# A change to a kernel

A Trainium2 kernel in raw Bass for eight cores. Each change is traced through the code before it is run; then its result is given, and at the end why.

## The inputs

From the reference program:

~~~python
D_MODEL = 1024
BATCH = 32
SEQ = 256
DEPTH = 4
DEC_BATCH = 4
DEC_SEQ = 1024
PAST_LEN = 256
GRID_W = 64
N_HEADS = 16
HEAD_DIM = D_MODEL // N_HEADS
WIN_ROWS_MAX = 8
WIN_COLS = 16
Q_COL_BLOCK = WIN_COLS
K_COL_BLOCK = 2 * WIN_COLS
CONV_WIDTH = 31
D_FF = 4 * D_MODEL
N_MIXERS = 2
N_ATTN = (DEPTH + 1) // 2
N_CONV = DEPTH // 2
RMS_EPS = 1e-6
LN_EPS = 1e-5
kernel_name = "hybrid_natten_conformer_flow_step"
def setup_inputs(seed: int = 0) -> dict:
    key = jax.random.key(seed)
    ks = jax.random.split(key, 21)
    d = D_MODEL
    def nrm(k, shape, s):
        return jax.random.normal(k, shape, jnp.float32) * s
    return {
        "x_prompt": nrm(ks[0], (BATCH, SEQ, d), 1.0),
        "x_sample": nrm(ks[1], (DEC_BATCH, DEC_SEQ, d), 1.0),
        "cache_k": nrm(ks[2], (DEC_BATCH, N_ATTN, PAST_LEN, N_HEADS, HEAD_DIM), 1.0),
        "cache_v": nrm(ks[3], (DEC_BATCH, N_ATTN, PAST_LEN, N_HEADS, HEAD_DIM), 1.0),
        "c": nrm(ks[4], (DEC_BATCH, d), 1.0),
        "c_ctx": nrm(ks[5], (d,), 1.0),
        "norm_g": 1.0 + nrm(ks[6], (DEPTH, 2, d), 0.02),
        "w_ada": nrm(ks[7], (DEPTH, d, 6 * d), 0.5 * d ** -0.5),
        "b_ada": nrm(ks[8], (DEPTH, 6 * d), 0.01),
        "w_qkv": nrm(ks[9], (N_ATTN, d, 3 * d), d ** -0.5),
        "w_o": nrm(ks[10], (N_ATTN, d, d), d ** -0.5),
        "rpb": nrm(ks[11], (N_ATTN, N_HEADS, 2 * WIN_ROWS_MAX - 1, 2 * WIN_COLS - 1), 0.1),
        "w_pw1": nrm(ks[12], (N_CONV, d, 2 * d), d ** -0.5),
        "w_dw": nrm(ks[13], (N_CONV, CONV_WIDTH, d), CONV_WIDTH ** -0.5),
        "b_dw": nrm(ks[14], (N_CONV, d), 0.01),
        "conv_ln_g": 1.0 + nrm(ks[15], (N_CONV, d), 0.02),
        "conv_ln_b": nrm(ks[16], (N_CONV, d), 0.01),
        "w_pw2": nrm(ks[17], (N_CONV, d, d), d ** -0.5),
        "w_up": nrm(ks[18], (DEPTH, d, D_FF), d ** -0.5),
        "w_down": nrm(ks[19], (DEPTH, D_FF, d), D_FF ** -0.5),
        "final_g": 1.0 + nrm(ks[20], (d,), 0.02),
    }
~~~

## The kernel

This version passes the check below. Parts that the changes do not touch are left out, as marked.

~~~python
import contextlib
import numpy as np
import concourse.bass as bass
import concourse.mybir as mybir
from concourse.bass_utils import run_bass_kernel_spmd
F32 = mybir.dt.float32
F32R = mybir.dt.float32r
BF16 = mybir.dt.bfloat16
U8 = mybir.dt.uint8
AF = mybir.ActivationFunctionType
ALU = mybir.AluOpType
D = 1024
TOK = 1536
NT = 3
DEPTH = 4
NEG = -30000.0
SEGP = 286
def piece_plan():
    plan = []
    for l in range(DEPTH):
        for j in range(12):
            plan.append(("ada", l, j))
# ... lines 23 to 40 left out
NPIECE = len(piece_plan())
PLAN = []
def tile_kf(w, f0, nf):
    return np.ascontiguousarray(
        w[:, f0:f0 + nf].reshape(8, 128, nf).transpose(1, 0, 2)).reshape(128, 8 * nf)
def build_wall(inp):
    wall = np.empty((NPIECE, 128, 4096), np.float32)
    for n, (kind, l, j) in enumerate(PLAN):
# ... lines 49 to 73 left out
VOFF = {}
# ... lines 75 to 80 left out
NV = _nv
def fm(v):
    return np.ascontiguousarray(np.asarray(v, np.float32).reshape(8, 128).T)
def row_start(r):
    return int(np.clip(r - 4, 0, 8))
def chunk_rows(c):
    out = []
    for rq in range(16):
        rs = row_start(rq)
        if rs <= 2 * c + 1 and rs + 7 >= 2 * c:
            out.append(rq)
    return out
# ... lines 93 to 135 left out
def build_ctab(inp):
    t = np.zeros((2, 128, 1152), np.float32)
    for i in range(2):
        w = np.asarray(inp["w_dw"][i], np.float32)
        tv = t[i].reshape(4, 32, 32, 9, 4)
        for fi in range(4):
            for d in range(9):
                for fo in range(4):
                    k = 4 * (d - 4) + fi - fo + 15
                    if 0 <= k < 31:
                        tv[fi, :, :, d, fo] = w[k].reshape(32, 32).T
    return t
def build_cst():
    m = np.zeros((128, 32), np.float32)
    p = np.arange(128)
    m[p, p % 32] = 1.0
    return m
NG, NTAU, PW, NWT = 32, 384, 432, 8
SMB, SQB = 6, 7
LNB = {0: (4, 5), 1: (SMB, SQB), 2: (4, 5)}
class Plan:
    def __init__(self):
        self.todo = {"pe": [], "act": [], "dve": [], "pool": [], "sp": []}
        self.count = {}
        self.at = {}
        self.freed = [None] * 8
        self.held = set()
        self.next_bank = 0
        self.n = {}
        self.loads = 0
        self.pieces = 0
        self.place = {}
        self.late = []
        self.later = []
        self.unfinished = []
    def add(self, engine, signal, kind, key, *more, by=1):
        self.todo[engine].append((kind, key) + more)
        self.count[signal] = self.count.get(signal, 0) + by
        self.at[(kind,) + key] = (signal, self.count[signal])
        return self.at[(kind,) + key]
    def turn(self, name):
        k = self.n.get(name, 0)
        self.n[name] = k + 1
        return k
    def bank(self, lo=0, hi=8):
        for _ in range(9):
            i = self.next_bank
            if i < lo or i >= hi:
                i = lo
            self.next_bank = i + 1
            if i not in self.held:
                return i, self.freed[i]
        assert False
    def load_piece(self, place, emptied=None):
        n = self.loads
        if n < NPIECE:
            self.loads += 1
            self.place[n] = place
            self.add("pool", f"ring{place}", "load", (n,), place, emptied, by=16)
    def take_piece(self, kind, l, j):
        n = self.pieces
        self.pieces += 1
        PLAN.append((kind, l, j))
        return n
    def drop_piece(self, n):
        self.load_piece(self.place[n], ("products", self.count["products"]))
    def tick(self, rate=1):
        for it in self.late:
            it[0] -= 1
        while self.late and self.late[0][0] <= 0:
            self.late.pop(0)[1]()
        for _ in range(rate):
            if self.later:
                self.later.pop(0)[1]()
    def flush(self):
        while self.late:
            self.late.pop(0)[1]()
        while self.later:
            self.later.pop(0)[1]()
    def want_normed(self, t):
        while any(it[1] == t for it in self.unfinished):
            if any(it[0] == t for it in self.later):
                self.later.pop(0)[1]()
            else:
                self.late.pop(0)[1]()
def slot_of(t):
    return 0 if t < 2 else 1
# ... lines 223 to 236 left out
def make_plan():
    p = Plan()
    at = p.at
# ... lines 240 to 248 left out
    def ada_piece(lo=0, hi=8):
        if not ada:
            return
        l, j = ada.pop(0)
        b, freed = p.bank(lo, hi)
        n = p.take_piece("ada", l, j)
        p.add("pe", "products", "ada", (l, j), n, b, freed)
        p.drop_piece(n)
        p.freed[b] = p.add("dve", "mods", "mods", (l, j), b)
        if j in (3, 9):
            p.add("dve", "mods", "coef", (l, j // 6))
    def norm_begin(l, k, banks=(5, 6, 7)):
        p.flush()
        nid = (l, k)
        for t in range(NT):
            p.unfinished.append((nid, t))
        p.held.update(banks)
        return {"nid": nid, "banks": banks, "cnt": [0] * NT}
    def norm_chunk(ctx, c, t, source, lag=3, over=None):
        l, k = ctx["nid"]
        s = p.turn("sq")
        p.add("act", "squares", "sq", (l, k, c, t), s, source, over)
        p.n["sq_slot", s] = ("nsum", l, k, c, t)
        p.late.append([lag, lambda: norm_sum(ctx, c, t, s)])
    def norm_sum(ctx, c, t, s):
        l, k = ctx["nid"]
        b = ctx["banks"][t]
        n = ctx["cnt"][t]
        ctx["cnt"][t] += 1
        p.add("pe", "products", "nsum", (l, k, c, t), s, b, n, p.freed[b] if n == 0 else None)
        if n == 7:
            m = p.turn("rstd")
            p.add("act", "rstd", "nln", (l, k, t), b, m)
            p.add("act", "rstd", "rstd", (l, k, t), b, m)
            p.n["rstd_slot", m] = ("rstd", l, k, t)
            for cc in range(8):
                p.later.append((t, lambda cc=cc: norm_out(ctx, cc, t)))
    def norm_out(ctx, c, t):
# ... lines 287 to 289 left out
        done = p.add("dve", "norm_mul", "nmul", (l, k, c, t), b, m)
# ... lines 291 to 296 left out
            p.add("act", "normed", "normed", (l, k, c, t), m, None)
        if c == 7:
            p.freed[b] = done
            p.held.discard(b)
            p.unfinished.remove((ctx["nid"], t))
    def dense(what, l, j, fc, t, n, ready):
        b, freed = p.bank()
        p.add("pe", "products", "dense", (what, l, j, fc, t), n, b, freed, ready)
        return b
    def residual(what, l, j, fc, t, fch, g0, b, ctx, lag):
        prod = ("oprod", l, fch, t) if what == "o" else ("dense", what, l, j, fc, t)
        p.freed[b] = p.add("dve", "resid", "resid", (what, l, j // 4 if what == "down" else 0, fch, t), prod, b, g0)
        if ctx is not None:
            norm_chunk(ctx, fch, t, p.freed[b], lag)
    def mlp(l, order):
# ... lines 312 to 342 left out
        for t in range(NT):
            for j in (6, 7):
                for fc in range(2):
                    b = dense("down", l, j, fc, t, last[j - 6], at["hid", l, 7, 3, t])
                    residual("down", l, j, fc, t, (j % 4) * 2 + fc, 40, b, ctx, 2)
                    p.tick(8)
        for n in last:
            p.drop_piece(n)
    def attention_tables(l):
        i = l // 2
        ended = ("products", p.count.get("products", 0)) if l else None
        p.add("pool", "ld_tab0", "tab", (i, 0), ended, by=16)
        p.add("pool", "ld_ck", "ck", (i,), by=16)
        p.add("pool", "ld_cv", "cv", (i,), by=16)
        p.add("pool", "ld_tab1", "tab", (i, 1), None, by=16)
    def attention(l, arriving=None):
# ... lines 359 to 367 left out
        def group(kind, key, n, ready, lo, hi, evac):
            state = {}
            def part(k0, k1):
                if k0 == 0:
                    state["b"], state["freed"] = p.bank(lo, hi)
                job = (n, state["b"], state["freed"], ready, k0, k1)
                if k1 < 8:
                    p.todo["pe"].append((kind, key) + job)
                else:
                    p.add("pe", "products", kind, key, *job)
                    evac(state["b"])
            return part
        def proj(m, hp, t, lo=0, hi=8):
            def evac(b):
                prod = ("proj", i, m, hp, t)
                if m == 0:
                    p.freed[b] = p.add("dve", "q_out", "q_out", (i, hp, t), prod, b)
                else:
                    s = p.turn("stage")
                    p.freed[b] = p.add("dve", "staged", "staged", (s,), prod, b)
                    p.add("pool", "kv_cast", "k_out", (i, hp, t), s)
                    p.n["stage_slot", s] = ("k_out", i, hp, t)
                    p.add("sp", f"kv{s % 4}", "kv_store", (s,), (i, hp, t), None, by=16)
            return group("proj", (i, m, hp, t), pieces["qk", hp // 2], ("normed", l, 0), lo, hi, evac)
        def vprod(j, blk, lo=0, hi=8):
            def evac(b):
                s = p.turn("stage")
                p.freed[b] = p.add("dve", "staged", "staged", (s,), ("vprod", i, j, blk), b)
                p.add("pool", "kv_cast", "v_out", (i, j, blk), s)
                p.n["stage_slot", s] = ("v_out", i, j, blk)
                p.add("sp", f"kv{s % 4}", "kv_store", (s,), None, (i, blk, j), by=16)
            return group("vprod", (i, j, blk), pieces["v", j], ("normed", l, 0), lo, hi, evac)
        def oprod(fch, t, lo=0, hi=8, ctx=None):
            def evac(b):
                residual("o", l, fch // 4, fch % 4, t, fch, 16, b, ctx, 2)
                if ctx is None:
                    stored = [at["kv_store", p.n["stage"] - 1 - m] for m in range(4)]
                    p.add("act", "squares", "sq_early", (l, fch), at["resid", "o", l, 0, fch, t], stored)
                    at["sq", l, 1, fch, t] = at["sq_early", l, fch]
            return group("oprod", (l, fch, t), pieces["o", fch // 4], at["att_out", i, 7, 4 * t // 2 + 1], lo, hi, evac)
        def whole(part):
            part(0, 8)
            p.tick(8)
        for t in range(NT):
            p.want_normed(t)
            parts = [proj(0, 0, t), proj(1, 0, t)]
# ... lines 414 to 419 left out
                        norm_chunk(arriving, c, t + 1, at["x", t + 1], 2)
                whole(part)
        p.drop_piece(pieces["v", 0])
        p.held.update(range(6))
        def ada_now():
            if ("ada", 0) in pieces and pieces["adas"]:
                n, la, ja = pieces["adas"].pop(0)
                b, freed = p.bank(6, 8)
                p.add("pe", "products", "ada", (la, ja), n, b, freed)
                p.drop_piece(n)
                p.freed[b] = p.add("dve", "mods", "mods", (la, ja), b)
                if ja in (3, 9):
                    p.add("dve", "mods", "coef", (la, ja // 6))
# ... lines 433 to 445 left out
        def scores(k):
            st = steps[k]
            b = 2 * (k % 2)
            p.add("pe", "products", "scores", (i, k), st, b, (p.freed[b], p.freed[b + 1]))
            if st["kind"] == "own":
                st["z"] = p.turn("z")
                for e in range(len(st["ent"])):
                    p.freed[b] = p.add("dve", "biased", "biased", (i, k, e), st, b, st["z"])
        def probs(k):
            st = steps[k]
            b = 2 * (k % 2)
            if st["kind"] == "own":
                p.add("act", "probs", "probs", (i, k), st, b, st["z"])
                p.n["z_slot", st["z"]] = ("probs", i, k)
            else:
                p.freed[b] = p.add("act", "probs", "probs", (i, k), st, b, None)
            p.freed[b + 1] = p.freed[b]
        def values(k):
            st = steps[k]
            p.add("pe", "products", "pv", (i, k), st, p.freed[st["bank"]] if st["first"] else None)
        def sums(k):
            st = steps[k]
            key = (i, st["hp"], st["blk"])
            if ("recip_at", st["bank"]) in p.n:
                p.n[("recip_before",) + key] = p.n["recip_at", st["bank"]]
            p.n["recip_at", st["bank"]] = ("att_out",) + key
            p.add("act", "recip", "sumln", key, k, st)
            p.add("act", "recip", "recip", (i, st["hp"], st["blk"]), st)
        def finish(k):
            st = steps[k]
            p.freed[st["bank"]] = p.add("dve", "att_out", "att_out", (i, st["hp"], st["blk"]), st)
# ... lines 477 to 547 left out
        for fch in range(8):
            p.late.append([2, lambda fch=fch: norm_sum(ctx, fch, 2, None)])
        for t in (0, 1):
            for fch in range(8):
                oprod(fch, t, 0, 8, ctx)(0, 8)
                p.tick(8)
        for j in range(2):
            p.drop_piece(pieces["o", j])
    def conv(l):
# ... lines 557 to 564 left out
        def build_w():
            g = built[0]
            if g < NG:
                built[0] += 1
                p.add("dve", "conv_w", "conv_w", (i, g), at.get(("conv", i, (g - NWT) // 4, 3)))
        def stats(ch):
            p.add("pe", "products", "cstat", (i, ch), [p.freed[SMB], p.freed[SQB]] if ch == 0 else [])
        def conv_chunk(ch):
            for f in range(4):
                b, freed = p.bank()
                p.add("pe", "products", "conv", (i, ch, f), b, freed)
                if f == 2 and sums:
                    stats(sums.pop(0))
                p.freed[b] = p.add("act", "conv_out", "conv_out", (i, ch, f), b)
                if f == 3:
                    p.add("dve", "conv_cp", "conv_cp", (i, ch))
                    p.add("act", "conv_sq", "conv_sq", (i, ch))
            sums.append(ch)
        for j in range(4):
            n = p.take_piece("pw1", l, j)
            for t in range(NT):
                p.want_normed(t)
                for fc in (0, 2, 1, 3):
# ... lines 588 to 593 left out
                        a = gbank[fc - 2]
                        p.freed[a] = p.add("dve", "glu", "glu", (i, j, fc - 2, t), s, a)
                        p.n["sig_slot", s] = ("glu", i, j, fc - 2, t)
                    p.tick(8)
                    if (j, t) >= (1, 0) and built[0] < 8 * j:
                        build_w()
            p.held.update((SMB, SQB))
            p.drop_piece(n)
            for side in range(2):
                p.add("dve", "halo", "halo", (i, j, side))
# ... lines 604 to 612 left out
        for _ in range(4):
            build_w()
        conv_chunk(6)
        conv_chunk(7)
        stats(sums.pop(0))
        p.add("act", "ln_stat", "lnmean", (i,))
        p.freed[SMB] = at["lnmean", i]
        p.add("act", "ln_stat", "lnmsq", (i,))
        p.freed[SQB] = p.add("dve", "ln_var", "lnvar", (i,))
        p.add("act", "ln_stat", "lnln", (i,))
        p.add("act", "ln_stat", "lnrstd", (i,))
        def ln_bcast(t):
            pm, pq = LNB[t]
            p.add("pe", "products", "lnb", (i, t, 0), pm, p.freed[pm])
            p.add("pe", "products", "lnb", (i, t, 1), pq, p.freed[pq])
            p.freed[pm] = p.add("act", "ln_copy", "ln_copy", (i, t, 0), pm)
            p.freed[pq] = p.add("act", "ln_copy", "ln_copy", (i, t, 1), pq)
        def ln_chunk(t, ch):
            engine = "pool" if ch in (2, 5, 7) else "dve"
            m = p.turn("ln_" + engine)
            p.add(engine, "ln_" + engine, "lnsub", (i, t, ch), m)
            p.add(engine, "ln_" + engine, "lnmul", (i, t, ch), m)
            p.add("act", "ln_out", "ln_out", (i, t, ch), m, engine)
            p.n["ln_slot", engine, m] = ("ln_out", i, t, ch)
        ns = [p.take_piece("pw2", l, j) for j in range(2)]
        ctx = norm_begin(l, 1, banks=(7, 6, 5))
        p.held.difference_update((5, 6))
        out_bank = {}
        def product(t, fch):
            out_bank[t, fch] = dense("pw2", l, fch // 4, fch % 4, t, ns[fch // 4], None)
        def gate(t, *chunks):
            for fch in chunks:
                b = out_bank[t, fch]
                done = ("pw2k", i, 7, fch) if t == 0 and fch < 4 else ("dense", "pw2", l, fch // 4, fch % 4, t)
                p.freed[b] = p.add("dve", "resid", "resid", ("pw2", l, 0, fch, t), done, b, 16)
                norm_chunk(ctx, fch, t, p.freed[b], 99)
        def sum_two():
            for _ in range(2):
                p.late.pop(0)[1]()
        ln_bcast(0)
        for ch in range(3):
            ln_chunk(0, ch)
        ln_bcast(1)
        ln_bcast(2)
        for ch in range(3, 8):
            ln_chunk(0, ch)
        for ch in range(8):
            ln_chunk(1, ch)
# ... lines 661 to 665 left out
        for fch in (4, 5, 6):
            product(0, fch)
        gate(0, 0, 1, 2, 3)
        product(0, 7)
        gate(0, 4, 5, 6, 7)
        for ch in range(8):
            ln_chunk(2, ch)
        for fch in range(7):
            product(1, fch)
            if 1 <= fch <= 4:
                sum_two()
        gate(1, 0)
        product(1, 7)
        gate(1, 1, 2, 3, 4, 5, 6, 7)
        p.want_normed(0)
        p.held.add(6)
        for fch in range(6):
# ... lines 683 to 691 left out
        for c, it in enumerate(p.late):
# ... lines 693 to 722 left out
class Waits:
    def __init__(self, engine, sems):
        self.engine, self.sems, self.seen = engine, sems, {}
    def wait_ge(self, name, value):
        if self.seen.get(name, 0) < value:
            self.seen[name] = value
            self.engine.wait_ge(self.sems[name], value)
def build_program():
    nc = bass.Bass("TRN2", target_bir_lowering=False)
    xT_d = nc.dram_tensor("xT", [D, TOK], F32, kind="ExternalInput").ap()
    wall_d = nc.dram_tensor("wall", [NPIECE, 128, 4096], F32, kind="ExternalInput").ap()
    vec_d = nc.dram_tensor("vecs", [128, NV], F32, kind="ExternalInput").ap()
    tab_d = nc.dram_tensor("tabs", [2, 8, 128, 2944], F32, kind="ExternalInput").ap()
    ckT_d = nc.dram_tensor("ckT", [2, D, 256], F32, kind="ExternalInput").ap()
    cv_d = nc.dram_tensor("cv", [2, 256, D], F32, kind="ExternalInput").ap()
    ct_d = nc.dram_tensor("ctab", [2, 128, 1152], F32, kind="ExternalInput").ap()
    cs_d = nc.dram_tensor("cst", [128, 32], F32, kind="ExternalInput").ap()
    yT_d = nc.dram_tensor("yT", [D, TOK], F32, kind="ExternalOutput").ap()
    kT_d = nc.dram_tensor("kTo", [2, D, TOK], F32, kind="ExternalOutput").ap()
    vo_d = nc.dram_tensor("vo", [2, TOK, D], F32, kind="ExternalOutput").ap()
    xT = nc.alloc_sbuf_tensor("xTs", [128, 8, TOK], F32)
    hT = nc.alloc_sbuf_tensor("hTs", [128, 8, TOK], BF16)
    vecs = nc.alloc_sbuf_tensor("vecs_s", [128, NV], F32)
    mods = [nc.alloc_sbuf_tensor(f"mod{n}", [128, 48, 2], F32) for n in range(2)]
    coefs = [nc.alloc_sbuf_tensor(f"coef{n}", [128, 2, 8, 2], F32) for n in range(2)]
    scond = nc.alloc_sbuf_tensor("scond", [128, 8, 2], BF16)
    cst = nc.alloc_sbuf_tensor("cst_s", [128, 32], BF16)
    wr = nc.alloc_sbuf_tensor("wr", [128, 1152], BF16)
    ones_b = nc.alloc_sbuf_tensor("onesb", [128, 128], BF16)
    sel = nc.alloc_sbuf_tensor("sel", [128, 128], F32)
    ring = [nc.alloc_sbuf_tensor(f"ring{i}", [128, 4096], BF16) for i in range(3)]
    big = nc.alloc_sbuf_tensor("big", [128, 77824], U8)
    scr = nc.alloc_sbuf_tensor("scr", [128, 30208], U8)
    psum = nc.alloc_psum_tensor("ps", [128, 4096], F32)
    ps = [psum[:, 512 * i:512 * i + 512] for i in range(8)]
    def cut(region, off, nbytes, dtype):
        return region[:, off:off + nbytes].bitcast(dtype)
    def V(name, n=1, j=0):
        o = VOFF[name] + j
        return vecs[:, o:o + n]
    def xs(c, t):
        return xT[:, c, t * 512:(t + 1) * 512]
    sq = [cut(scr, 1024 * n, 1024, BF16) for n in range(6)]
    nrstd = [cut(scr, 6144 + 2048 * n, 2048, F32) for n in range(2)]
    ntmp = [cut(scr, 10240 + 2048 * n, 2048, F32) for n in range(3)]
    nstg = [cut(scr, 16384 + 2048 * n, 2048, F32) for n in range(4)]
    hid = cut(big, 0, 16 * TOK * 2, BF16).rearrange("p (c t) -> p c t", c=16)
# ... lines 770 to 775 left out
    sq_early = [cut(big, 61440 + 1024 * n, 1024, BF16) for n in range(8)]
# ... lines 777 to 790 left out
    lnt = {"dve": [cut(big, tail + 2048 * n, 2048, F32) for n in range(2)],
           "pool": [cut(big, tail + 4096 + 2048 * n, 2048, F32) for n in range(2)]}
    lmean = cut(big, tail + 8192, 2048, F32)
    lrstd = cut(big, tail + 10240, 2048, F32)
    lcp = [cut(big, tail + 12288 + 2048 * n, 2048, F32) for n in range(6)]
    plan = make_plan()
    at, slot, place = plan.at, plan.n, plan.place
    n96 = 32 * NT
    def tensor_program(e, sems):
        w = Waits(e, sems)
        for job in plan.todo["pe"]:
            kind, key = job[0], job[1]
            if kind == "dense":
# ... lines 804 to 817 left out
                for kc in range(nk):
                    ins = e.matmul(ps[b], lhsT=wv[:, kc, fc * fw:(fc + 1) * fw],
                                   rhs=src[:, kc, t * 512:(t + 1) * 512],
                                   start=(kc == 0), stop=(kc == nk - 1))
                ins.then_inc(sems["products"], 1)
            elif kind == "ada":
                n, b, freed = job[2:]
# ... lines 825 to 828 left out
                for fc in range(4):
                    for kc in range(8):
                        ins = e.matmul(ps[b][:, fc * 2:fc * 2 + 2],
                                       lhsT=ring[place[n]][:, kc * 512 + fc * 128:kc * 512 + fc * 128 + 128],
                                       rhs=scond[:, kc, :], start=(kc == 0), stop=(kc == 7))
                ins.then_inc(sems["products"], 1)
            elif kind == "nsum":
                s, b, n, freed = job[2:]
                w.wait_ge(*at[("sq",) + key])
                w.wait_ge(*at["sel",])
                if freed:
                    w.wait_ge(*freed)
                squares = sq[s % 6] if s is not None else sq_early[key[2]]
                e.matmul(ps[b], lhsT=ones_b[:, :], rhs=squares[:, :],
                         start=(n == 0), stop=(n == 7)).then_inc(sems["products"], 1)
            elif kind in ("proj", "vprod", "oprod"):
                n, b, freed, ready, k0, k1 = job[2:]
# ... lines 846 to 868 left out
                if k1 == 8:
                    ins.then_inc(sems["products"], 1)
            elif kind == "scores":
                i, _ = key
# ... lines 873 to 902 left out
                ins.then_inc(sems["products"], 1)
            elif kind == "pv":
# ... lines 905 to 913 left out
                for ent in st["ent"]:
# ... lines 915 to 930 left out
                    for par in range(2):
                        ins = e.matmul(ps[b][64 * par:64 * par + 64, 256 + c0:256 + c0 + n],
                                       lhsT=ones_b[:, 0:64], rhs=pt[:, par, o:o + n], start=False, stop=True,
                                       skip_group_check=True)
                ins.then_inc(sems["products"], 1)
            elif kind == "conv":
                i, ch, f = key
# ... lines 938 to 945 left out
                for d in ds:
                    for q in range(4):
                        o = (d * 4 + f) * 32
                        ins = e.matmul(ps[b][32 * q:32 * q + 32, 0:NTAU],
                                       lhsT=wt[(4 * ch + q) % NWT][:, o:o + 32],
                                       rhs=s4[:, 4 * cl + q, :, d:d + 64],
                                       start=(d == ds[0]), stop=(d == ds[-1]))
                ins.then_inc(sems["products"], 1)
            elif kind == "cstat":
                i, ch = key
# ... lines 956 to 960 left out
                for half, b in ((0, SMB), (1, SQB)):
                    src = sqc[:, half * 1536:(half + 1) * 1536]
                    for t in range(NT):
                        ins = e.matmul(ps[b][32 * t:32 * t + 32, :], lhsT=ones_b[:, 0:32],
                                       rhs=src[:, t * 512:(t + 1) * 512],
                                       start=(ch == 0), stop=(ch == 7), skip_group_check=True)
                ins.then_inc(sems["products"], 1)
            elif kind == "lnb":
                i, t, which = key
                b, freed = job[2:]
                w.wait_ge(*at["lnrstd", i])
                if freed:
                    w.wait_ge(*freed)
                src = lrstd if which else lmean
                e.matmul(ps[b], lhsT=sel[32 * t:32 * t + 32, :], rhs=src[32 * t:32 * t + 32, :],
                         start=True, stop=True).then_inc(sems["products"], 1)
            elif kind == "pw2k":
                i, kc, fch = key
# ... lines 979 to 983 left out
                e.matmul(ps[fch][:, :], lhsT=ring[place[n]][:, kc * 512 + fch * 128:kc * 512 + fch * 128 + 128],
                         rhs=hT[:, kc, 0:512], start=(kc == 0), stop=(kc == 7)).then_inc(sems["products"], 1)
            else:
                assert False, kind
    def scalar_program(e, sems):
        w = Waits(e, sems)
        for job in plan.todo["act"]:
            kind, key = job[0], job[1]
            if kind == "cond":
                w.wait_ge(*at["vecs",])
                e.activation(out=scond[:, :, :].rearrange("p c s -> p (c s)"), in_=V("cond", 16),
                             func=AF.Silu).then_inc(sems["cond"], 1)
            elif kind == "sq":
                l, k, c, t = key
                s, source, over = job[2:]
                w.wait_ge(*source)
                if over:
                    w.wait_ge(*over)
                if ("sq_slot", s - 6) in slot:
                    w.wait_ge(*at[slot["sq_slot", s - 6]])
                e.activation(out=sq[s % 6][:, :], in_=xs(c, t), func=AF.Square).then_inc(sems["squares"], 1)
            elif kind == "sq_early":
                l, c = key
                source, stored = job[2:]
                w.wait_ge(*source)
                for store in stored:
                    w.wait_ge(*store)
                e.activation(out=sq_early[c][:, :], in_=xs(c, 2), func=AF.Square).then_inc(sems["squares"], 1)
            elif kind == "nln":
                l, k, t = key
                b, m = job[2:]
                w.wait_ge(*at["vecs",])
                w.wait_ge(*at["nsum", l, k, 7, t])
                if ("rstd_slot", m - 2) in slot:
                    w.wait_ge(*at[slot["rstd_slot", m - 2]])
                e.activation(out=nrstd[m % 2][:, :], in_=ps[b], func=AF.Ln, bias=V("epsr"),
                             scale=1.0 / D).then_inc(sems["rstd"], 1)
# ... lines 1021 to 1042 left out
            elif kind == "relu":
# ... lines 1044 to 1046 left out
                if ("relu_slot", u - 3) in slot:
                    w.wait_ge(*at[slot["relu_slot", u - 3]])
                e.activation(out=relu_t[u % 3][:, :], in_=ps[b], func=AF.Relu).then_inc(sems["relu"], 1)
            elif kind == "probs":
                i, k = key
# ... lines 1052 to 1056 left out
                if z is not None:
                    w.wait_ge(*at["biased", i, k, len(st["ent"]) - 1])
                    e.activation(out=pT[k % 4][:, :, 0:n], in_=zb[z % 2][:, :, 0:n],
                                 func=AF.Exp).then_inc(sems["probs"], 1)
                else:
                    w.wait_ge(*at["scores", i, k])
# ... lines 1063 to 1066 left out
                    else:
                        e.activation(out=pT[k % 4][:, :, :], in_=two, func=AF.Exp).then_inc(sems["probs"], 1)
            elif kind == "sumln":
                i, hp, blk = key
# ... lines 1071 to 1073 left out
                if ("recip_before",) + key in slot:
                    w.wait_ge(*at[slot[("recip_before",) + key]])
                e.activation(out=rcp[st["bank"] % 2][:, :], in_=ps[st["bank"]][:, 256:512],
                             func=AF.Ln).then_inc(sems["recip"], 1)
            elif kind == "recip":
                st = job[2]
# ... lines 1080 to 1082 left out
            elif kind == "sig":
# ... lines 1084 to 1087 left out
                if ("sig_slot", s - 2) in slot:
                    w.wait_ge(*at[slot["sig_slot", s - 2]])
                e.activation(out=sgt[s % 2][:, :], in_=ps[b], func=AF.Sigmoid).then_inc(sems["sig"], 1)
            elif kind == "conv_out":
                i, ch, f = key
                b = job[2]
                w.wait_ge(*at["conv", i, ch, f])
                e.activation(out=vv[:, ch, f::4], in_=ps[b][:, 0:NTAU], func=AF.Identity,
                             bias=V("bdw", 1, i * 8 + ch)).then_inc(sems["conv_out"], 1)
            elif kind == "conv_sq":
                i, ch = key
                w.wait_ge(*at["conv_out", i, ch, 3])
                if ch:
                    w.wait_ge(*at["cstat", i, ch - 1])
                e.activation(out=sqc[:, 1536:3072], in_=vv[:, ch, :], func=AF.Square).then_inc(sems["conv_sq"], 1)
            elif kind == "lnmean":
                w.wait_ge(*at["cstat", key[0], 7])
                e.activation(out=lmean[0:n96, :], in_=ps[SMB][0:n96, :], func=AF.Copy,
                             scale=1.0 / D).then_inc(sems["ln_stat"], 1)
            elif kind == "lnmsq":
                w.wait_ge(*at["lnmean", key[0]])
                e.activation(out=lnt["dve"][0][0:n96, :], in_=lmean[0:n96, :],
                             func=AF.Square).then_inc(sems["ln_stat"], 1)
            elif kind == "lnln":
                w.wait_ge(*at["lnvar", key[0]])
                e.activation(out=lrstd[0:n96, :], in_=lrstd[0:n96, :], func=AF.Ln,
                             bias=V("epsl")[0:n96]).then_inc(sems["ln_stat"], 1)
            elif kind == "lnrstd":
                w.wait_ge(*at["lnln", key[0]])
                e.activation(out=lrstd[0:n96, :], in_=lrstd[0:n96, :], func=AF.Exp,
                             scale=-0.5).then_inc(sems["ln_stat"], 1)
            elif kind == "ln_copy":
                i, t, which = key
                w.wait_ge(*at["lnb", i, t, which])
                e.activation(out=lcp[2 * t + which][:, :], in_=ps[job[2]][:, :],
                             func=AF.Copy).then_inc(sems["ln_copy"], 1)
            elif kind == "ln_out":
                i, t, ch = key
                m, engine = job[2:]
                w.wait_ge(*at["lnmul", i, t, ch])
                e.activation(out=hT[:, ch, t * 512:(t + 1) * 512], in_=lnt[engine][m % 2][:, :], func=AF.Silu,
                             scale=V("lng", 1, i * 8 + ch),
                             bias=V("lnb", 1, i * 8 + ch)).then_inc(sems["ln_out"], 1)
            else:
                assert False, kind
    def vector_program(e, sems):
        w = Waits(e, sems)
        for job in plan.todo["dve"]:
            kind, key = job[0], job[1]
            if kind == "q_out":
# ... lines 1138 to 1140 left out
                e.tensor_scalar(out=qb[hp % 2][:, t * 512:(t + 1) * 512], in0=ps[b], scalar1=0.125, scalar2=None,
                                op0=ALU.mult).then_inc(sems["q_out"], 1)
            elif kind == "mods":
                l, j = key
# ... lines 1145 to 1153 left out
            elif kind == "coef":
                l, k = key
                w.wait_ge(*at["mods", l, 3 + 6 * k])
                e.scalar_tensor_tensor(
                    out=coefs[l % 2][:, k, :, :], in0=mods[l % 2][:, 8 + 24 * k:16 + 24 * k, :], scalar=1.0,
                    in1=V("ng", 8, (l * 2 + k) * 8).unsqueeze(2).to_broadcast([128, 8, 2]),
                    op0=ALU.add, op1=ALU.mult).then_inc(sems["mods"], 1)
            elif kind == "nmul":
                l, k, c, t = key
# ... lines 1163 to 1211 left out
            elif kind == "att_out":
# ... lines 1213 to 1215 left out
                e.tensor_tensor(out=oT[:, hp, blk * 256:(blk + 1) * 256], in0=ps[st["bank"]][:, 0:256],
                                in1=rcp[st["bank"] % 2][:, :], op=ALU.mult).then_inc(sems["att_out"], 1)
            elif kind == "glu":
                i, j, cl, t = key
# ... lines 1220 to 1225 left out
                e.tensor_tensor(out=uv[:, cl, :, 2 * t:2 * t + 2, 4:68],
                                in0=ps[a][:, :].rearrange("p (s w f) -> p f s w", s=2, f=4),
                                in1=sgt[s % 2][:, :].rearrange("p (s w f) -> p f s w", s=2, f=4),
                                op=ALU.mult).then_inc(sems["glu"], 1)
            elif kind == "halo":
                i, j, side = key
# ... lines 1232 to 1235 left out
                e.tensor_scalar(out=out, in0=in0, scalar1=V("flag"), scalar2=None,
                                op0=ALU.mult).then_inc(sems["halo"], 1)
            elif kind == "conv_w":
                i, g = key
# ... lines 1240 to 1245 left out
                e.tensor_tensor(out=wt[g % NWT][:, :].rearrange("p (j c) -> p j c", j=36),
                                in0=cst[:, :].unsqueeze(1).to_broadcast([128, 36, 32]),
                                in1=wr[:, g * 36:(g + 1) * 36].unsqueeze(2).to_broadcast([128, 36, 32]),
                                op=ALU.mult).then_inc(sems["conv_w"], 1)
            elif kind == "conv_cp":
                i, ch = key
                w.wait_ge(*at["conv_out", i, ch, 3])
                if ch:
                    w.wait_ge(*at["cstat", i, ch - 1])
                e.tensor_copy(out=sqc[:, 0:1536], in_=vv[:, ch, :]).then_inc(sems["conv_cp"], 1)
            elif kind == "lnvar":
                w.wait_ge(*at["lnmsq", key[0]])
                e.scalar_tensor_tensor(out=lrstd[0:n96, :], in0=ps[SQB][0:n96, :], scalar=1.0 / D,
                                       in1=lnt["dve"][0][0:n96, :], op0=ALU.mult,
                                       op1=ALU.subtract).then_inc(sems["ln_var"], 1)
            elif kind == "lnsub":
                i, t, ch = key
                m = job[2]
                w.wait_ge(*at["ln_copy", i, t, 1])
                if ("ln_slot", "dve", m - 2) in slot:
                    w.wait_ge(*at[slot["ln_slot", "dve", m - 2]])
                e.tensor_tensor(out=lnt["dve"][m % 2][:, :], in0=vv[:, ch, t * 512:(t + 1) * 512],
                                in1=lcp[2 * t][:, :], op=ALU.subtract).then_inc(sems["ln_dve"], 1)
            elif kind == "lnmul":
                m = job[2]
                w.wait_ge(*at[("lnsub",) + key])
                e.tensor_tensor(out=lnt["dve"][m % 2][:, :], in0=lnt["dve"][m % 2][:, :],
                                in1=lcp[2 * key[1] + 1][:, :], op=ALU.mult).then_inc(sems["ln_dve"], 1)
            else:
                assert False, kind
    def pool_program(e, sems):
# ... lines 1277 to 1391 left out
    with contextlib.ExitStack() as st:
        sems = {name: st.enter_context(nc.semaphore(name)) for name in plan.count}
# ... lines 1394 to 1400 left out
_CACHE = {}
# ... lines 1402 to 1408 left out
    xs = inp["x_sample"].astype(np.float32, copy=False)
    roles = []
    for core in range(8):
# ... lines 1412 to 1421 left out
    for core in range(8):
# ... lines 1423 to 1444 left out
    for core in range(8):
# ... lines 1446 to 1462 left out
~~~

## The check

Each version is built for the chip and then run in the instruction-level simulator with its race detector on. The run must end, and the outputs must be finite and agree with the reference within bounds. A version can fail by a data race, a semaphore race, a deadlock, NaN or inf, wrong values, a read of memory that it has not written, or a refusal by the build. The simulator fills memory that was never written with NaN and refuses most reads of bytes that still belong to an earlier tile.

## Change 1, to the kernel above

~~~diff
--- before.py
+++ after.py
@@ -152,7 +152,7 @@
     return m
 NG, NTAU, PW, NWT = 32, 384, 432, 8
 SMB, SQB = 6, 7
-LNB = {0: (4, 5), 1: (SMB, SQB), 2: (4, 5)}
+LNB = {0: (4, 5), 1: (SMB, SQB), 2: (2, 3)}
 class Plan:
     def __init__(self):
         self.todo = {"pe": [], "act": [], "dve": [], "pool": [], "sp": []}
@@ -168,6 +168,7 @@
         self.late = []
         self.later = []
         self.unfinished = []
+        self.leaving = []
     def add(self, engine, signal, kind, key, *more, by=1):
         self.todo[engine].append((kind, key) + more)
         self.count[signal] = self.count.get(signal, 0) + by
@@ -199,7 +200,15 @@
         return n
     def drop_piece(self, n):
         self.load_piece(self.place[n], ("products", self.count["products"]))
+    def let_go(self):
+        for it in self.leaving:
+            self.held.discard(it[1])
+        del self.leaving[:]
     def tick(self, rate=1):
+        for it in self.leaving:
+            it[0] -= 1
+        while self.leaving and self.leaving[0][0] <= 0:
+            self.held.discard(self.leaving.pop(0)[1])
         for it in self.late:
             it[0] -= 1
         while self.late and self.late[0][0] <= 0:
@@ -259,6 +268,7 @@
             p.add("dve", "mods", "coef", (l, j // 6))
     def norm_begin(l, k, banks=(5, 6, 7)):
         p.flush()
+        p.let_go()
         nid = (l, k)
         for t in range(NT):
             p.unfinished.append((nid, t))
@@ -266,9 +276,10 @@
         return {"nid": nid, "banks": banks, "cnt": [0] * NT}
     def norm_chunk(ctx, c, t, source, lag=3, over=None):
         l, k = ctx["nid"]
-        s = p.turn("sq")
+        mine = l % 2 and k == 1
+        s = p.turn("sq_conv" if mine else "sq")
         p.add("act", "squares", "sq", (l, k, c, t), s, source, over)
-        p.n["sq_slot", s] = ("nsum", l, k, c, t)
+        p.n["sq_slot", mine, s] = ("nsum", l, k, c, t)
         p.late.append([lag, lambda: norm_sum(ctx, c, t, s)])
     def norm_sum(ctx, c, t, s):
         l, k = ctx["nid"]
@@ -297,7 +308,7 @@
             p.add("act", "normed", "normed", (l, k, c, t), m, None)
         if c == 7:
             p.freed[b] = done
-            p.held.discard(b)
+            p.leaving.append([5, b])
             p.unfinished.remove((ctx["nid"], t))
     def dense(what, l, j, fc, t, n, ready):
         b, freed = p.bank()
@@ -345,7 +356,7 @@
                 for fc in range(2):
                     b = dense("down", l, j, fc, t, last[j - 6], at["hid", l, 7, 3, t])
                     residual("down", l, j, fc, t, (j % 4) * 2 + fc, 40, b, ctx, 2)
-                    p.tick(8)
+                    p.tick(3)
         for n in last:
             p.drop_piece(n)
     def attention_tables(l):
@@ -407,7 +418,7 @@
             return group("oprod", (l, fch, t), pieces["o", fch // 4], at["att_out", i, 7, 4 * t // 2 + 1], lo, hi, evac)
         def whole(part):
             part(0, 8)
-            p.tick(8)
+            p.tick(2)
         for t in range(NT):
             p.want_normed(t)
             parts = [proj(0, 0, t), proj(1, 0, t)]
@@ -420,6 +431,7 @@
                         norm_chunk(arriving, c, t + 1, at["x", t + 1], 2)
                 whole(part)
         p.drop_piece(pieces["v", 0])
+        p.let_go()
         p.held.update(range(6))
         def ada_now():
             if ("ada", 0) in pieces and pieces["adas"]:
@@ -550,7 +562,7 @@
         for t in (0, 1):
             for fch in range(8):
                 oprod(fch, t, 0, 8, ctx)(0, 8)
-                p.tick(8)
+                p.tick(2)
         for j in range(2):
             p.drop_piece(pieces["o", j])
     def conv(l):
@@ -594,9 +606,10 @@
                         a = gbank[fc - 2]
                         p.freed[a] = p.add("dve", "glu", "glu", (i, j, fc - 2, t), s, a)
                         p.n["sig_slot", s] = ("glu", i, j, fc - 2, t)
-                    p.tick(8)
+                    p.tick(2)
                     if (j, t) >= (1, 0) and built[0] < 8 * j:
                         build_w()
+            p.let_go()
             p.held.update((SMB, SQB))
             p.drop_piece(n)
             for side in range(2):
@@ -613,6 +626,7 @@
         for _ in range(4):
             build_w()
         conv_chunk(6)
+        p.add("act", "warm", "warm", (i, 0))
         conv_chunk(7)
         stats(sums.pop(0))
         p.add("act", "ln_stat", "lnmean", (i,))
@@ -621,17 +635,21 @@
         p.freed[SQB] = p.add("dve", "ln_var", "lnvar", (i,))
         p.add("act", "ln_stat", "lnln", (i,))
         p.add("act", "ln_stat", "lnrstd", (i,))
+        p.add("act", "warm", "warm", (i, 1))
         def ln_bcast(t):
             pm, pq = LNB[t]
             p.add("pe", "products", "lnb", (i, t, 0), pm, p.freed[pm])
             p.add("pe", "products", "lnb", (i, t, 1), pq, p.freed[pq])
-            p.freed[pm] = p.add("act", "ln_copy", "ln_copy", (i, t, 0), pm)
-            p.freed[pq] = p.add("act", "ln_copy", "ln_copy", (i, t, 1), pq)
+            p.add("act", "ln_copy", "ln_copy", (i, t, 0), pm)
+            p.add("act", "ln_copy", "ln_copy", (i, t, 1), pq)
         def ln_chunk(t, ch):
             engine = "pool" if ch in (2, 5, 7) else "dve"
             m = p.turn("ln_" + engine)
             p.add(engine, "ln_" + engine, "lnsub", (i, t, ch), m)
-            p.add(engine, "ln_" + engine, "lnmul", (i, t, ch), m)
+            done = p.add(engine, "ln_" + engine, "lnmul", (i, t, ch), m)
+            if engine == "dve":
+                for b in LNB[t]:
+                    p.freed[b] = done
             p.add("act", "ln_out", "ln_out", (i, t, ch), m, engine)
             p.n["ln_slot", engine, m] = ("ln_out", i, t, ch)
         ns = [p.take_piece("pw2", l, j) for j in range(2)]
@@ -650,11 +668,10 @@
             for _ in range(2):
                 p.late.pop(0)[1]()
         ln_bcast(0)
-        for ch in range(3):
+        for ch in range(4):
             ln_chunk(0, ch)
         ln_bcast(1)
-        ln_bcast(2)
-        for ch in range(3, 8):
+        for ch in range(4, 8):
             ln_chunk(0, ch)
         for ch in range(8):
             ln_chunk(1, ch)
@@ -667,16 +684,20 @@
             product(0, fch)
         gate(0, 0, 1, 2, 3)
         product(0, 7)
+        p.held.update(LNB[2])
+        ln_bcast(2)
         gate(0, 4, 5, 6, 7)
         for ch in range(8):
             ln_chunk(2, ch)
-        for fch in range(7):
+        for fch in range(5):
             product(1, fch)
-            if 1 <= fch <= 4:
+            if fch >= 1:
                 sum_two()
-        gate(1, 0)
-        product(1, 7)
-        gate(1, 1, 2, 3, 4, 5, 6, 7)
+        gate(1, 0, 1, 2)
+        for fch in (5, 6, 7):
+            product(1, fch)
+        gate(1, 3, 4, 5, 6, 7)
+        p.held.difference_update(LNB[2])
         p.want_normed(0)
         p.held.add(6)
         for fch in range(6):
@@ -749,6 +770,7 @@
     cst = nc.alloc_sbuf_tensor("cst_s", [128, 32], BF16)
     wr = nc.alloc_sbuf_tensor("wr", [128, 1152], BF16)
     ones_b = nc.alloc_sbuf_tensor("onesb", [128, 128], BF16)
+    warm = nc.alloc_sbuf_tensor("warm", [128, 1], F32)
     sel = nc.alloc_sbuf_tensor("sel", [128, 128], F32)
     ring = [nc.alloc_sbuf_tensor(f"ring{i}", [128, 4096], BF16) for i in range(3)]
     big = nc.alloc_sbuf_tensor("big", [128, 77824], U8)
@@ -763,6 +785,7 @@
     def xs(c, t):
         return xT[:, c, t * 512:(t + 1) * 512]
     sq = [cut(scr, 1024 * n, 1024, BF16) for n in range(6)]
+    sq_conv = [cut(scr, 16384 + 1024 * n, 1024, BF16) for n in range(12)]
     nrstd = [cut(scr, 6144 + 2048 * n, 2048, F32) for n in range(2)]
     ntmp = [cut(scr, 10240 + 2048 * n, 2048, F32) for n in range(3)]
     nstg = [cut(scr, 16384 + 2048 * n, 2048, F32) for n in range(4)]
@@ -838,7 +861,10 @@
                 w.wait_ge(*at["sel",])
                 if freed:
                     w.wait_ge(*freed)
-                squares = sq[s % 6] if s is not None else sq_early[key[2]]
+                if s is None:
+                    squares = sq_early[key[2]]
+                else:
+                    squares = sq_conv[s % 12] if key[0] % 2 and key[1] == 1 else sq[s % 6]
                 e.matmul(ps[b], lhsT=ones_b[:, :], rhs=squares[:, :],
                          start=(n == 0), stop=(n == 7)).then_inc(sems["products"], 1)
             elif kind in ("proj", "vprod", "oprod"):
@@ -968,7 +994,7 @@
             elif kind == "lnb":
                 i, t, which = key
                 b, freed = job[2:]
-                w.wait_ge(*at["lnrstd", i])
+                w.wait_ge(*at["lnrstd" if which else "lnmean", i])
                 if freed:
                     w.wait_ge(*freed)
                 src = lrstd if which else lmean
@@ -999,9 +1025,12 @@
                 w.wait_ge(*source)
                 if over:
                     w.wait_ge(*over)
-                if ("sq_slot", s - 6) in slot:
-                    w.wait_ge(*at[slot["sq_slot", s - 6]])
-                e.activation(out=sq[s % 6][:, :], in_=xs(c, t), func=AF.Square).then_inc(sems["squares"], 1)
+                mine = l % 2 and k == 1
+                squares = sq_conv if mine else sq
+                if ("sq_slot", mine, s - len(squares)) in slot:
+                    w.wait_ge(*at[slot["sq_slot", mine, s - len(squares)]])
+                e.activation(out=squares[s % len(squares)][:, :], in_=xs(c, t),
+                             func=AF.Square).then_inc(sems["squares"], 1)
             elif kind == "sq_early":
                 l, c = key
                 source, stored = job[2:]
@@ -1100,6 +1129,13 @@
                 if ch:
                     w.wait_ge(*at["cstat", i, ch - 1])
                 e.activation(out=sqc[:, 1536:3072], in_=vv[:, ch, :], func=AF.Square).then_inc(sems["conv_sq"], 1)
+            elif kind == "warm":
+                i, which = key
+                w.wait_ge(*at["vecs",])
+                if 2 * i + which:
+                    w.wait_ge("warm", 2 * i + which)
+                e.activation(out=warm[:, :], in_=V("epsl"),
+                             func=AF.Silu if which else AF.Ln).then_inc(sems["warm"], 1)
             elif kind == "lnmean":
                 w.wait_ge(*at["cstat", key[0], 7])
                 e.activation(out=lmean[0:n96, :], in_=ps[SMB][0:n96, :], func=AF.Copy,
@@ -1261,16 +1297,19 @@
             elif kind == "lnsub":
                 i, t, ch = key
                 m = job[2]
-                w.wait_ge(*at["ln_copy", i, t, 1])
+                pm = LNB[t][0]
+                w.wait_ge(*at["lnb", i, t, 0])
+                w.wait_ge(*at["conv_out", i, ch, 3])
                 if ("ln_slot", "dve", m - 2) in slot:
                     w.wait_ge(*at[slot["ln_slot", "dve", m - 2]])
                 e.tensor_tensor(out=lnt["dve"][m % 2][:, :], in0=vv[:, ch, t * 512:(t + 1) * 512],
-                                in1=lcp[2 * t][:, :], op=ALU.subtract).then_inc(sems["ln_dve"], 1)
+                                in1=ps[pm][:, :], op=ALU.subtract).then_inc(sems["ln_dve"], 1)
             elif kind == "lnmul":
                 m = job[2]
                 w.wait_ge(*at[("lnsub",) + key])
+                w.wait_ge(*at["ln_copy", key[0], key[1], 1])
                 e.tensor_tensor(out=lnt["dve"][m % 2][:, :], in0=lnt["dve"][m % 2][:, :],
-                                in1=lcp[2 * key[1] + 1][:, :], op=ALU.mult).then_inc(sems["ln_dve"], 1)
+                                in1=ps[LNB[key[1]][1]][:, :], op=ALU.mult).then_inc(sems["ln_dve"], 1)
             else:
                 assert False, kind
     def pool_program(e, sems):
~~~

### Trace

1. The hunks in order.
- LNB[2] moves from banks (4, 5) to (2, 3).
- `leaving` and `let_go` delay `held.discard(b)` after a norm by five ticks.
- `norm_chunk` uses a second counter `sq_conv` for odd l with k = 1.
- Tick rates fall from 8 to 3 or 2.
- `let_go()` is added before three hold updates.
- ACT gains `warm` jobs.
- `ln_bcast` no longer sets `freed`; DVE `lnmul` does.
- `ln_bcast(2)`, products and gates are reordered.
- New buffers: `warm` of [128, 1], and `sq_conv`, 12 slots of 1024 bytes at scr 16384.
- `lnb` half 0 waits for `lnmean` in place of `lnrstd`.
- `lnsub` and `lnmul` on DVE read PSUM banks in place of `lcp`.

2. Banks of LNB[2]. Can `lnb` of t = 2 overwrite a live product in bank 2 or 3? The pw2k jobs write `ps[fch]`, fch 0 to 3. `gate(0, 0, 1, 2, 3)` sets `freed` of their banks to the resid jobs before `ln_bcast(2)`, which passes `p.freed[2]` and `p.freed[3]`. Lines 661 to 665, which fill `out_bank` for those four, are left out. If `next_bank` is 4 there, products (0,4), (0,5), (0,6) take 4, 5, 6; bank 7 is held, so (0,7) takes 0. Then 2 and 3 are held: products (1,0) to (1,4) take 1, 4, 5, 6, 0. Gating 0, 1, 2 releases 1, 4, 5, which go to (1,5), (1,6), (1,7). No ungated bank is reused.

3. Does `freed` still cover the ACT copies, now that `ln_copy` does not set it? `lnmul` waits `at["ln_copy", key[0], key[1], 1]`, a later count of the same semaphore as copy 0, so both copies are complete before `lnmul` runs. For t = 1 the last DVE chunk is ch 6 and frees banks 6 and 7. The norm sum of t = 0 begins in bank 7 with that value, because `sum_two` runs after `ln_chunk(1, 6)`. The pool chunks 2, 5 and 7 have an engine that may not touch PSUM; `freed` excludes them, and `lcp` is still written for them. The reuse of banks is ordered.

4. Leaving list. Can a late discard release a bank that has been held anew? `norm_begin`, attention and the pw1 loop all call `let_go()` before their `held.update`. In the conv tail, bank 7 stays held longer after `want_normed(0)`, with 6 also held; banks 0 to 5 remain for the first six products of t = 2. Lines 683 to 691 are left out. No printed line assigns an occupied bank.

5. Slower ticks. Does an `nln` of t + 2 on ACT come before the outputs of t? Two norm rows share `nrstd[m % 2]`. In the last down loop there are four ticks of 3 per t, so 12 outputs are popped against 8 needed; between t = 0 and t = 2 there are 24. The oprod loop gives 16 per t. The conv tail calls `want_normed(0)` before any norm sum of t = 2. That ordering holds.

6. The squares. Layer 1 uses s = 0 to 23 and layer 3 uses 24 to 47. s = 0 has no predecessor; s = 12 waits the sum of s = 0, planned in the first `sum_two`; s = 47 waits that of 35. The reader takes `sq_conv[s % 12]` under the same condition on l and k. The keys 0 and False compare equal, so the slot lookups match. The bytes are scr 16384 to 28672 of 30208, covering all four `nstg` slots (to 24576). The users of `nstg` and the other scr cuts are in left-out lines, so aliasing stays undecided.

7. `warm`. The four writes wait for 0, 1, 2 and 3 on a semaphore that only ACT increments, once per job. `V("epsl")` is covered by the `vecs` wait. Nothing reads the tile. This closes.

8. Cycles. PE runs `lnb` 0, `lnb` 1, pw2k, products of t = 0, `lnb` 2, products of t = 1. `lnb` 2 needs resids 2 and 3, which DVE queues after the chunks of t = 1. ACT queues the squares of gate(0, 0 to 3), then `ln_copy` of t = 2. Each waits only for jobs planned earlier, so no cycle shows.

9. `lnt["dve"][0]`. `lnvar` reads it and `lnsub` m = 0 writes it. Earlier the wait on `ln_copy(0, 1)` passed through `lnrstd`, `lnln` and `lnvar`. Now `lnsub` waits `lnb(0, 0)`, which waits `lnmean` and no longer `lnrstd`. The write by `lnmsq` is ordered, since DVE itself waited for it at `lnvar`. What remains is a write after a read on one queue; the Trainium skill's Vector engine page says the next operation does not start until the pipe empties, which protects a completed read even though it is no visibility fence. Ordered in practice, with no semaphore.

10. The direct PSUM reads. Each instruction has one PSUM and one SBUF tensor input, which is legal. Who else touches the bank at that time? For t = 0, half 0, bank 4:
- ACT `ln_copy` does `w.wait_ge(*at["lnb", i, t, which])` and reads `ps[job[2]]`, bank 4.
- DVE `lnsub` does `w.wait_ge(*at["lnb", i, t, 0])` and reads `ps[pm]`, bank 4, all 128 partitions.
Both become ready on one increment of `products`. Does the other wait of `lnsub` separate them? `conv_out(i, 0, 3)` is long past, and `ln_slot` concerns `ln_out`. Does anything make `ln_copy` wait for `lnsub`? No line does. ACT may still be running `lnln`, `lnrstd` or `warm`, so the copy can land during any of `lnsub`.
The Trainium skill's PSUM page states that two engines on one bank and quadrant collide, ScalarE reads with VectorE reads included, and that readers then get wrong data. The old code ordered every DVE use by reading `lcp` after `ln_copy(t, 1)`.

11. Half 1 for comparison. `lnmul` waits `ln_copy(t, 1)` before reading bank 5, so that pair is ordered for the first chunk and all later ones. Only the mean half is exposed: bank 4 for t = 0, bank 6 for t = 1, bank 2 for t = 2. For t = 1, `lnsub(1, 0)` also waits `lnb(1, 0)` alone, so the same gap recurs in both conv layers.

12. Weighing. Bank reuse, slots, ticks and `warm` close on printed lines. The scr overlap is undecided, and step 9 is a mild concern. The firmest finding is the unordered pair of reads of one bank by ACT and DVE in step 10, met first at `lnb(0, 0)` of the first conv layer. Two reads change no bytes, so a detector that counts only conflicts with a write would let it through. The forecast leans to a reported bank conflict, with real doubt.

Verdict before the run: it fails with a data race (chance of passing: 44 in 100).

### Result

The version failed with a data race.

~~~text
RaceCondition: Single-core race (core 0)
WRITE(big) without proper synchronization with prior op READ(big) which is DVE instruction #621, but this WRITE is only synchronized with DVE instructions through #620.
Prior Instruction I-23078 : DVE TensorScalarPtr out=[dt.float32@big_set+14848:[[19456, 96], [1, 512]]] in=[dt.float32@ps_set+3584:[[4096, 96], [1, 512]], 0.0009765625, dt.float32@big_set+12288:[[19456, 96], [1, 512]]] op0=AluOpType.mult reverse0=False op1=AluOpType.subtract reverse1=False apply_transpose=False is_tensor_scalar_addr=False is_scalar_tensor_tensor=True is_tensor_tensor_scan=False negate_second_output=False  update:S[ln_var]++1
Current Instruction I-23080 : DVE TensorTensor out=[dt.float32@big_set+12288:[[19456, 128], [1, 512]]] in=[dt.float32@big_set:[[19456, 128], [1, 512]], dt.float32@ps_set+2048:[[4096, 128], [1, 512]]] op=AluOpType.subtract  update:S[ln_dve]++1
~~~

## Trying a fix

Step 9: `lnvar` (#621, I-23078) reads `lnt["dve"][0]` at big+12288; `lnsub` (I-23080) writes it, ordered only through #620. Queue order is no semaphore. Waiting for `ln_copy` half 0 restores the path through `lnln`, which waits `lnvar`, and also separates step 10's reads.

~~~diff
--- before.py
+++ after.py
@@ -1299,5 +1299,5 @@
                 m = job[2]
                 pm = LNB[t][0]
-                w.wait_ge(*at["lnb", i, t, 0])
+                w.wait_ge(*at["ln_copy", i, t, 0])
                 w.wait_ge(*at["conv_out", i, ch, 3])
                 if ("ln_slot", "dve", m - 2) in slot:
~~~

ACT issues `ln_copy` after `lnln` has waited for `lnvar`, so its count orders the write after that read in both conv layers. The copy also waits for `lnb` half 0, so the PSUM data is present. No cycle is added: the following `lnmul` already waits for copy 1, and neither copy depends on `lnsub`. The overlap of `sq_conv` with left-out scr users remains the main risk, and the detector stopped before any use of `sq_conv`. Chance of passing: 80 in 100.

The patched version passed the check.

The run confirms that one changed wait removes the report and that nothing else fails the check; the patched version was not run on a chip. It cures the race. It gives up an early start: for t = 0, `lnsub` again waits behind `lnrstd`. "neither copy depends on `lnsub`" is too wide: the copies of t = 2 follow resids that DVE queues after the t = 1 chunks. No other printed place needs mending.

## Why change 1 failed

The deciding rule, that program order on one DVE queue is not synchronization, comes from the message. Before the change, the wait for `ln_copy` (0, 1) protected this scratch slot. In the second conv layer the first `lnsub` has m = 15 and writes slot 1, and an `lnmul` with such a wait precedes the write to slot 0. Harm on a chip is unclear: the Vector engine page measures stale reads after writes.

The trace in hindsight. The outcome was reached by a wrong cause: step 12 ranked the bank reads of step 10 first. Step 9 had the reported pair and passed it as ordered; step 12 kept it only as a mild concern. False there as applied to this pair: "the next operation does not start until the pipe empties". "Ordered in practice" rested on it and is unsupported. The same page adds that a next operation that is not held starts earlier, and here all operands start in quadrant 0, so nothing holds `lnsub`.

False in step 11: "waits `lnb(1, 0)` alone". That `lnsub` has m = 5 and waits for `ln_out` of m = 3, chunk (0, 4), queued on ACT behind `ln_copy` (1, 0). So bank 6 is ordered; in the failing version banks 4 and 2 stay exposed.

The patched version lacks this second fault as well, since its `lnsub` waits for `ln_copy` (t, 0). No run reported the collision. Steps 2, 4 and 6 rested on left-out lines, so the claim of step 12 that bank reuse closes "on printed lines" was too strong.

To carry over. When a wait is moved to an earlier producer, list every buffer the old chain protected, including scratch slots reused on the same DVE queue, and treat a pair there without a wait or an explicit drain between as a race for the detector.
